# A change to a kernel

A Trainium2 kernel in raw Bass. Each change is traced through the code before it is run; then its result is given, and at the end why.

## The inputs

From the reference program:

~~~python
D_MODEL = 1024
BATCH = 1
SEQ = 1024
DEPTH = 1
GRID_W = 64
CTX_LEN = 256
N_MOD = 6
DIFF_HEADS = 4
DIFF_DH = 64
DIFF_VD = 2 * DIFF_DH
ATTN_WIDTH = DIFF_HEADS * DIFF_VD
HY_WIDTH = D_MODEL - ATTN_WIDTH
HY_ORDER = 2
HY_DIRS = 2
HY_EMB_DIM = 33
HY_BANDS = (HY_EMB_DIM - 1) // 2
HY_FILTER_ORDER = 64
HY_DECAY_TARGET = 1e-2
HY_FAST_DECAY_PCT = 0.3
HY_SLOW_DECAY_PCT = 1.5
Q_COLS = DIFF_HEADS * 2 * DIFF_DH
K_COLS = Q_COLS
V_COLS = ATTN_WIDTH
HY_COLS = (HY_ORDER + 1) * HY_WIDTH
IN_COLS = Q_COLS + K_COLS + V_COLS + HY_COLS
MIX_WIDTH = ATTN_WIDTH + HY_WIDTH
D_FF = 2816
SHORT_CONV = 3
ROPE_BASE = 10000.0
QBLOCK = 128
EPS = 1e-6
F32 = jnp.float32
CHUNK = 64
LEFT_CHUNKS = 8
HEAD_DIM = 64
N_HEADS_A = 8
N_HEADS_B = 8
WIDTH_A = N_HEADS_A * HEAD_DIM
WIDTH_B = N_HEADS_B * HEAD_DIM
MAX_REL = 128
N_REL = 2 * MAX_REL + 1
QUERY_BLOCK = 128
CONV_WIDTH = 3
IN_WIDTH = 3 * WIDTH_A + 3 * WIDTH_B + 2 * D_MODEL
_drawn_inputs = setup_inputs
def setup_inputs(seed=0):
    out = dict(first_inputs(seed))
    for name, value in second_inputs(seed + 1).items():
        if name != "x":
            out[name + "_2"] = value
    return out
def setup_inputs(seed=0):
    import zlib
    import numpy as np
    out = dict(_drawn_inputs(seed))
    spreads = {}
    factors = {'b_mod': 3.11,
     'norm_mix': 8.0,
     'norm_ffn': 8.0,
     'lam_q1': 8.0,
     'lam_k1': 8.0,
     'lam_q2': 5.138,
     'lam_k2': 22.221,
     'subln': 8.0,
     'hy_conv_b': 5.324,
     'hy_freq': 8.0,
     'hy_norm': 8.0,
     'ffn_conv_b': 8.0,
     'norm1_g_2': 5.795,
     'q_norm_g_2': 8.0,
     'k_norm_g_2': 8.0,
     'rel_bias_2': 6.343,
     'norm2_g_2': 3.804,
     'ffn_conv_b_2': 7.855}
    for name, (base, spread) in spreads.items():
        noise = np.random.default_rng([zlib.crc32(name.encode()), seed]).standard_normal(out[name].shape)
        drawn = base * np.exp(spread * noise) if base else spread * noise
        out[name] = __import__('jax').numpy.asarray(drawn.astype(out[name].dtype))
    for name, factor in factors.items():
        out[name] = (out[name] * factor).astype(out[name].dtype)
    return out
~~~

## The kernel

This version passes the check below. Parts that the changes do not touch are left out, as marked.

~~~python
from contextlib import ExitStack
import math
import numpy as np
import concourse.bass as bass
from concourse import mybir
F32 = mybir.dt.float32
F32R = mybir.dt.float32r
ALU = mybir.AluOpType
ACT = mybir.ActivationFunctionType
AX = mybir.AxisListType
DFF = 2816
NF = DFF // 128
# ... lines 13 to 81 left out
    def mark(self, *key):
        self.count += self.by
        assert self.final or key not in self.value, key
        assert not self.final or self.value[key] == self.count, key
        self.value[key] = self.count
        return self.sem, self.by
    def at(self, *key):
        assert not self.final or key in self.value, key
        return self.sem, self.value.get(key, self.by)
# ... lines 91 to 95 left out
    def then_inc(self, *a):
        return self
# ... lines 98 to 104 left out
    def wait_ge(self, sem, value):
        if self.seen.get(id(sem), 0) < value:
            self.seen[id(sem)] = value
            self.x.wait_ge(sem, value)
# ... lines 109 to 228 left out
    before = j - 2 if k.sched[j - 2][2] in PRODUCTS else None
# ... lines 230 to 312 left out
def take(k, e, name, i):
# ... lines 314 to 342 left out
def pe_start(k, e):
    s, PS, H = k.start, k.PS, k.H
    P = k.pairs_start
    free = {b: [] for b in range(8)}
# ... lines 347 to 352 left out
    free[6] = [s.act.at("lam")]
# ... lines 354 to 363 left out
        free[b] = [s.dve.at("arg", i, 0)]
# ... lines 365 to 374 left out
        free[b] = free[b + 1] = [s.dve.at("hw", o, mt)]
    def mod(n):
        j, u, _ = take(k, e, "wmod", n)
# ... lines 378 to 390 left out
        free[6], free[7] = [s.act.at("mod", o)], [s.dve.at("modc", o)]
    def transform(o, i):
        part, ft = i // 4, i % 4
        j, uh, ul = take(k, e, ("fcos", "fsin")[part], ft)
# ... lines 395 to 417 left out
    for i in range(8):
# ... lines 419 to 429 left out
        elif i == 1:
            e.wait_ge(*s.dve.at("rx_inv"))
            for t in range(10):
# ... lines 433 to 436 left out
                x = e.matmul(PS[:, bx, blk(t % 4)], k.ident[0:10, t:t + 1].to_broadcast([10, 128]), rx_rows(k), start=True, stop=True, skip_group_check=True)
# ... lines 438 to 702 left out
    before = k.slots_qkv[key][1]
# ... lines 704 to 709 left out
def pe_qkv(k, e, free):
# ... lines 711 to 726 left out
    free[6], free[7] = [k.start.act.at("mod", 1)], [k.start.dve.at("modc", 1)]
    held = {}
    for u_ in range(4):
        j, uh, ul = take(k, e, "wqkv", 8 + u_)
# ... lines 731 to 742 left out
    for n, u_ in enumerate((1, 2, 3, 0)):
        if u_ == 0:
            j, *held[0] = take(k, e, "wqkv", 8)
# ... lines 746 to 755 left out
    free[0], free[1] = [s.dve.at("vc")], [s.act.at("vc")]
# ... lines 757 to 762 left out
        free[6] = [s.dve.at("rsin", n, h)]
# ... lines 764 to 768 left out
    for n in range(8):
        j, uh, ul = take(k, e, "wqkv", n)
# ... lines 771 to 777 left out
        free[b] = free[b + 1] = [s.act.at("rope", n)]
# ... lines 779 to 788 left out
    for n in range(12):
        j, uh, ul = take(k, e, "whyp", n)
# ... lines 791 to 797 left out
        free[b] = free[b + 1] = [s.dve.at("hy", n, 1)]
# ... lines 799 to 802 left out
    free[7] = [s.dve.at("modx")]
# ... lines 804 to 932 left out
        before = k.slots_qkv[key][1]
# ... lines 934 to 986 left out
def pe_att1(k, e, free):
# ... lines 988 to 991 left out
    def scores(j):
        h, t = j // 8, j % 8
        e.wait_ge(*k.in_head[h % 2].at(h, 2))
        for c, (a, b) in enumerate(CHUNKS):
            for m in range(2):
                claim(3 * m + c)
                r = slice(64 * m, 64 * m + 64)
                x = e.matmul(PS[:, 3 * m + c, 0:b - a], k.q1[r, h % 2, blk(t)], k.k1[r, h % 2, a:b], start=True, stop=True)
                free[3 * m + c] = [s.act.at("exp", j, m)]
                if c == 2:
                    x.then_inc(*s.pe.mark("s", j, m))
    def turn(j, c):
        claim(6)
        e.wait_ge(*s.dve.at("w", j))
        n = 4 if c < 2 else 2
        for q in range(n):
            x = e.transpose(PS[:, 6, blk(q)], k.E1[:, j % 2, 0, blk(4 * c + q)], k.ident[:, :])
        x.then_inc(*s.pe.mark("turn", j, c))
        free[6] = [(s.dve if c else s.act).at("turn", j, c)]
    def values_of(g, kbs):
        if kbs[0] == 0:
            claim(7)
        for j in (2 * g, 2 * g + 1):
            for c in range(3):
                e.wait_ge(*(s.dve if c else s.act).at("turn", j, c))
# ... lines 1017 to 1021 left out
    def norms(g):
# ... lines 1023 to 1027 left out
        if g:
            e.wait_ge(*s.pool.at("r", g - 1))
            for t in range(2):
                i = 2 * (g - 1) + t
                x = e.matmul(PS[:, 7, blk(t)], k.fac1[:, 1, i:i + 1].to_broadcast([128, 128]), k.ident[:, :], start=True, stop=True)
            free[7] = [s.act.at("r", g - 1)]
        x.then_inc(*s.pe.mark("norms", g))
    scores(0)
    for j in range(37):
        if j + 1 < 32:
            scores(j + 1)
        if j < 32:
            turn(j, 0)
# ... lines 1041 to 1045 left out
        if j < 32:
            turn(j, 1)
        if 2 <= j < 34:
            values_of(g, [8, 9] if j % 2 else [0, 1, 2, 3, 4])
        if j < 32:
            turn(j, 2)
    return free
def act_att1(k, e):
# ... lines 1054 to 1058 left out
    def exponents(j, m):
        sj = j % 2
        if j >= 2:
            e.wait_ge(*(s.pe.at("turn", j - 2, 2) if m == 0 else s.dve.at("w", j - 2)))
# ... lines 1063 to 1065 left out
    def turn(j):
        g = j // 2
        if g >= 2:
            e.wait_ge(*s.pe.at("pv", g - 2))
        e.wait_ge(*s.pe.at("turn", j, 0))
        e.activation(k.WT1[:, g % 2, 0:4, blk(j % 2)], PS[:, 6, :].rearrange("p (k n) -> p k n", k=4), ACT.Copy).then_inc(*s.act.mark("turn", j, 0))
# ... lines 1072 to 1093 left out
    for j in range(38):
# ... lines 1095 to 1098 left out
        if j < 32:
            turn(j)
# ... lines 1101 to 1105 left out
def dve_att1(k, e):
# ... lines 1107 to 1125 left out
    def turn(j, c):
        g = j // 2
        if g >= 2:
            e.wait_ge(*s.pe.at("pv", g - 2))
        n = 4 if c < 2 else 2
        e.wait_ge(*s.pe.at("turn", j, c))
        e.tensor_copy(k.WT1[:, g % 2, 4 * c:4 * c + n, blk(j % 2)], PS[:, 6, 0:128 * n].rearrange("p (k n) -> p k n", k=n)).then_inc(*s.dve.mark("turn", j, c))
    def squares_of(g):
        at = blk(g, 2)
# ... lines 1135 to 1140 left out
    for j in range(36):
# ... lines 1142 to 1146 left out
        if j < 32:
            turn(j, 1)
            turn(j, 2)
# ... lines 1150 to 1173 left out
def pe_hyena(k, e, free):
# ... lines 1175 to 1178 left out
    for o in range(2):
        for c, banks in [(0, range(6)), (1, range(6)), (2, range(6)), (0, (6, 7)), (1, (6, 7)), (2, (6, 7)), (3, range(8))]:
            e.wait_ge(*s.dve.at("plus", o, c))
            e.wait_ge(*(s.pool.at("minus", 0, c) if o == 0 and c < 3 else s.dve.at("minus", o, c)))
            for b in banks:
                claim(b)
                x = e.transpose(PS[:, b, blk(c)], mirror_slot(k, c)[:, blk(b)], k.ident[:, :])
                if c == 3:
                    x.then_inc(*s.pe.mark("turn", o, 3, b))
            if c < 3 and banks[-1] == 7:
                x.then_inc(*s.pe.mark("turn", o, c))
        for b in range(8):
            free[b] = [s.dve.at("p_lo", o, b)]
        for ft in range(8):
            j, uh, ul = take(k, e, "dfwd", ft)
# ... lines 1194 to 1204 left out
        for ft in range(whole):
            j, uh, ul = take(k, e, "dinv", ft)
# ... lines 1207 to 1216 left out
        for c in range(4):
# ... lines 1218 to 1220 left out
            for ft, pm in order:
                if ft not in held:
                    held[ft] = take(k, e, "dinv", ft)
# ... lines 1224 to 1233 left out
def act_hyena(k, e):
# ... lines 1235 to 1237 left out
    for o in range(2):
        for b in range(8):
# ... lines 1240 to 1242 left out
            e.wait_ge(*s.pe.at("turn", o, 3, b))
# ... lines 1244 to 1360 left out
def pool_hyena(k, e):
# ... lines 1362 to 1364 left out
    def load_k(o, ft):
        q = ft % 2
        e.wait_ge(*(s.dve.at("q", o, ft - 2) if ft >= 2 else s.pe.at("turn", o, 2) if ft == 0 else s.pe.at("turn", o, 3, 7)))
# ... lines 1368 to 1390 left out
def sp_hyena(k, e):
# ... lines 1392 to 1395 left out
    e.wait_ge(*k.att1.pe.at("turn", 31, 2))
# ... lines 1397 to 1411 left out
def pe_halves(k, e, O, free):
# ... lines 1413 to 1426 left out
    for n in range(O.begun):
        j, *u = take(k, e, O.units, n)
# ... lines 1429 to 1439 left out
        elif n == 1:
            e.wait_ge(*k.hyena.dve.at("norm_inv"))
            for h in range(2):
                claim(6 + h)
                for b in range(4):
                    x = e.matmul(PS[:, 6 + h, blk(b)], k.ident[0:4, b:b + 1].to_broadcast([4, 128]), k.rh[:, blk(h)], start=True, stop=True, skip_group_check=True)
                x.then_inc(*s.pe.mark("hy_spread", h))
                free[6 + h] = [k.hyena.dve.at("out", h, 3)]
    for t, (n, h) in enumerate(O.seq):
        if O.starts(t) and n not in held or t >= 6:
            j, *u = take(k, e, O.units, n)
# ... lines 1451 to 1472 left out
def half_spread(k, e, O, free, h):
    e.wait_ge(*O.s.dve.at("norm_inv", h))
    for t in range(4):
        x = e.matmul(k.PS[:, 6 + h, blk(t)], k.ident[0:4, t:t + 1].to_broadcast([4, 128]), k.rn[:, h, :], start=True, stop=True, skip_group_check=True)
# ... lines 1477 to 1642 left out
def pe_up(k, e, F, free):
# ... lines 1644 to 1648 left out
        free[b] = [up_left(F, x, i)]
# ... lines 1650 to 1655 left out
    def pre1(i):
        j, uh, ul = take(k, e, F.up, i)
# ... lines 1658 to 1664 left out
    free = half_sum(k, e, O, free, 1)
    pre1(1)
    free = half_spread(k, e, O, free, 1)
# ... lines 1668 to 2014 left out
        free[d] = [s.dve.at("x", "m3", d)]
# ... lines 2016 to 2040 left out
    before = {"m2": "m1", "m5": "m7", "m4": "m6"}.get(x)
# ... lines 2042 to 2142 left out
        free[b] = [s.dve.at("fac", h, 2 if w else 1)]
# ... lines 2144 to 2212 left out
def pe_values(k, e, F, h, free):
    s, PS, H = k.proj2, k.PS, k.H
    for vs in range(2):
        for u_ in range(4):
            j, uh, ul = take(k, e, "proj2", 32 + 4 * vs + u_)
# ... lines 2218 to 2356 left out
    before = k.slots_proj2[key][1]
# ... lines 2358 to 2360 left out
    sl, before = k.slots_proj2[key]
# ... lines 2362 to 2390 left out
        free[2] = [s.dve.at("m", i)]
    free = pe_values(k, e, F, 0, free)
    free = pe_values(k, e, F, 1, free)
# ... lines 2394 to 2516 left out
    br, p, s = n // 4, n % 4, n % 2
    if n >= 2:
        e.wait_ge(*k.att2.pe.at("pv", 4 * (n - 2) + 3))
    at = k.in_pair[s]
# ... lines 2521 to 2566 left out
        if i == NP2 - 8:
            for n in P2[6]:
                e.wait_ge(*s.dve.at("n", n))
            for h in range(2):
                e.wait_ge(*k.st_res[h].at(k.mid, 7))
            load_x(0)
            load_x(1)
    for vs in range(2):
        for i in range(4):
            e.wait_ge(*k.st_ev[k.slots_proj2["v", vs, i][0]].at("proj2", "v", vs, i))
    for m in range(16):
        e.wait_ge(*k.st_ev[k.slots_proj2["n", m][0]].at("proj2", "n", m))
    e.wait_ge(*s.pe.at("m6", NP2 - 1))
    load_queries(k, e, 0)
    load_pair(k, e, 0)
    load_queries(k, e, 1)
    e.wait_ge(*s.pe.at("m7", NP2 - 1))
    load_bias(k, e, 0)
    e.wait_ge(*s.dve.at("x", 7, 1))
    e.dma_start(k.d_x[7], k.xs[:, 1, :]).then_inc(*k.st_xs[1].mark(7))
    store(NP2 - 1)
def load_bias(k, e, p):
    h = slice(2 * p, 2 * p + 2)
    e.dma_start(k.B[:, h, :], k.A["bias2"][h].rearrange("h p n -> p h n")).then_inc(*k.in_bias[p].mark(p))
def bias_edges(k, e, p, signal):
    h = slice(2 * p, 2 * p + 2)
    e.wait_ge(*k.in_bias[p].at(p))
    e.memset(k.B[0:64, h, 576:640], -1e30).then_inc(*signal.mark("bias", p, 0))
    e.memset(k.B[64:128, h, 0:64], -1e30).then_inc(*signal.mark("bias", p, 1))
def sp_proj2(k, e):
    load_weights(k, e, k.unit_proj2 + 15)
    for h in range(2):
        e.wait_ge(*k.mid.dve.at("o", 7, h))
    e.dma_start(k.mask2[:, :], k.A["mask2"][:, :]).then_inc(*k.in_mask.mark(0))
    load_weights(k, e, k.unit_branch + 2)
    e.wait_ge(*k.att2.act.at("exp", 2, 1))
NS = 6
UNITS = [(br, p, t) for br in range(2) for p in range(4) for t in range(8)]
NU = len(UNITS)
NG = NU // 2
def span(br, t):
    lo = max(0, t - 4) if br == 0 else 0
    return lo, (t + 1 - lo) * 128
def slot(u, hh):
    return (2 * u + hh) % NS
def score_at(u):
    return 512 * (u % 2) if span(UNITS[u][0], UNITS[u][2])[1] <= 512 else 0
def scores_of(k, u, hh):
    n = span(UNITS[u][0], UNITS[u][2])[1]
    return k.two(2 * hh)[:, score_at(u):score_at(u) + n]
def turns_att2():
    out, n = [], 0
    for br, p, t in UNITS:
        m, unit = span(br, t)[1] // 128, []
        for c in range(0, m, 4):
            w = min(4, m - c)
            for heads in (((0, 1),) if w <= 2 else ((0,), (1,))):
                unit.append((heads, c, w, 4 + n % 2, "dve" if br and len(unit) % 2 else "act"))
                n += 1
        out.append(unit)
    return out
def turn_out(k, u, x):
    (br, p, t), (heads, c, w, b, eng) = UNITS[u], k.turns_att2[u][x]
    lo = span(br, t)[0]
    n = len(heads)
    src = k.PS[:, b, 0:n * w * 128].rearrange("p (h k n) -> p h k n", h=n, k=w)
    return k.WT2[:, u // 2 % 2, heads[0]:heads[0] + n, lo + c:lo + c + w, blk(t % 2)], src
def turned(k, u, x):
    return (k.att2.dve if k.turns_att2[u][x][4] == "dve" else k.att2.act).at("turn", u, x)
def slot_free(k, e, u, hh):
    j = 2 * u + hh - NS
    if j >= 0:
        e.wait_ge(*k.att2.pe.at("turn", j // 2, len(k.turns_att2[j // 2]) - 1))
def value_sums(g):
    br, p, t = UNITS[2 * g]
    kbs = range(max(0, t - 4) if br == 0 else 0, t + 2)
    cols = {kb: slice(128 if kb > t else 0, 128 if br == 0 and kb == t - 4 else 256) for kb in kbs}
    return [(kb, cols[kb]) for kb in [t] + [kb for kb in kbs if kb != t]]
def pe_att2(k, e, free):
    s, PS = k.att2, k.PS
# ... lines 2647 to 2653 stand in the diff
        e.wait_ge(*k.in_pair[pn % 2].at(pn, 1))
# ... lines 2655 to 2672 stand in the diff
        for x in xs:
            if x >= len(k.turns_att2[u]):
                continue
            heads, c, w, b, eng = k.turns_att2[u][x]
            claim(b)
            for i, hh in enumerate(heads):
                e.wait_ge(*(s.act.at("exp", u, hh) if br == 0 else s.pool.at("w", u, hh)))
                src = k.E2 if br == 0 else k.Sc
                for q in range(w):
                    y = e.transpose(PS[:, b, blk(w * i + q)], src[:, slot(u, hh), blk(c + q)], k.ident[:, :])
            y.then_inc(*s.pe.mark("turn", u, x))
            free[b] = [turned(k, u, x)]
    def values_of(g, half):
        br, p, t = UNITS[2 * g]
        pn, b = 4 * br + p, 6 + g % 2
        sums = value_sums(g)
        m = len(sums) // 2
        if half == 0:
            for u in (2 * g, 2 * g + 1):
                for x in range(len(k.turns_att2[u])):
                    e.wait_ge(*turned(k, u, x))
            claim(b)
        for i, (kb, cols) in list(enumerate(sums))[m * half:m + m * half]:
            for hh in range(2):
                r = slice(64 * hh, 64 * hh + 64)
                x = e.matmul(PS[r, b, cols], k.v2[:, pn % 2, kb, r], k.WT2[:, g % 2, hh, kb, cols], start=(i == 0), stop=(i == 2 * m - 1),
                             skip_group_check=True)
        if half == 0:
            return
        free[b] = [s.dve.at("o", g) if br == 0 else s.dve.at("o_lo", g)]
        if br == 0:
            e.wait_ge(*s.dve.at("inv", 2 * g + 1))
            for i in range(2):
                for hh in range(2):
                    c = 2 * hh + i
                    x = e.matmul(PS[64 * hh:64 * hh + 64, b, blk(2 + i)], k.rr[:, g % 2, c:c + 1].to_broadcast([128, 64]), k.ident[:, :],
                                 start=True, stop=True, skip_group_check=True)
        x.then_inc(*s.pe.mark("pv", g))
# ... lines 2711 to 2724 stand in the diff
    st, E, Sc = k.st2, k.E2, k.Sc
    def exponents(u, hh):
        br, p, t = UNITS[u]
        n, sl = span(br, t)[1], slot(u, hh)
        if br == 0:
            ev = E[:, sl, 0:n]
            e.wait_ge(*s.dve.at("max", u, hh))
            if u >= 3:
                e.wait_ge(*s.dve.at("inv", u - 3))
            e.activation(ev, ev, ACT.Exp, bias=st[:, sl, 0:1], accum_out=st[:, sl, 1:2]).then_inc(*s.act.mark("exp", u, hh))
            return
        z = scores_of(k, u, hh)
        slot_free(k, e, u, hh)
        e.wait_ge(*s.pe.at("s", u, hh))
        e.activation(E[:, sl, 0:n], z, ACT.Sigmoid, scale=-1.0).then_inc(*s.act.mark("keep", u, hh))
        e.wait_ge(*s.dve.at("biased", NU // 2 - 1, 1))
        e.activation(Sc[:, sl, 0:n], z, ACT.Sigmoid).then_inc(*s.act.mark("take", u, hh))
    def turn(u, xs):
        for x in xs:
            if x < len(k.turns_att2[u]) and k.turns_att2[u][x][4] == "act":
                to, src = turn_out(k, u, x)
                if u == 0:
                    after(e, *k.st_ev)
                if u >= 4:
                    e.wait_ge(*s.pe.at("pv", u // 2 - 2))
                e.wait_ge(*s.pe.at("turn", u, x))
                e.activation(to, src, ACT.Copy).then_inc(*s.act.mark("turn", u, x))
    def factors(g):
        e.wait_ge(*s.pe.at("pv", g))
        if g:
            e.wait_ge(*s.dve.at("o_lo", g - 1))
        e.activation(k.Rb2[:, :], PS[:, 6 + g % 2, 256:512], ACT.Copy).then_inc(*s.act.mark("r", g))
    def high(g):
        br, p, t = UNITS[2 * g]
        if br == 0:
            e.wait_ge(*s.dve.at("o", g))
            src = k.Rb2[:, :]
        else:
            e.wait_ge(*s.pe.at("pv", g))
            src = PS[:, 6 + g % 2, 0:256]
        e.activation(H[:, 0, 4 * br + p, blk(t // 2, 256)], src, ACT.Copy).then_inc(*s.act.mark("o_hi", g))
    for hh in range(2):
        exponents(0, hh)
    for u in range(NU + 4):
        soon = u + 1 < NU and UNITS[u + 1][0] == 0
        later = u + 2 < NU and UNITS[u + 2][0] == 1
        if soon:
            exponents(u + 1, 0)
        if later:
            exponents(u + 2, 0)
        if u < NU:
# ... lines 2776 to 2785 stand in the diff
            high((u - 5) // 2)
        if u >= 4 and u % 2 == 0 and u - 4 < NU and UNITS[u - 4][0] == 1:
            high(u // 2 - 2)
def dve_att2(k, e):
    s, PS, H = k.att2, k.PS, k.H
    st, E, B = k.st2, k.E2, k.B
    e.wait_ge(*k.proj2.pe.at("m4", NP2 - 1))
    def biased(u, hh):
        br, p, t = UNITS[u]
        if u == 2:
            after(e, *k.st_xs)
        n, sl = span(br, t)[1], slot(u, hh)
        ev = E[:, sl, 0:n]
        slot_free(k, e, u, hh)
        e.wait_ge(*(s if p else k.proj2).dve.at("bias", p, 1))
        e.wait_ge(*s.pe.at("s", u, hh))
        e.tensor_tensor(ev, scores_of(k, u, hh), B[:, 2 * p + hh, 640 - n:640], ALU.add).then_inc(*s.dve.mark("biased", u, hh))
        e.wait_ge(*s.dve.at("biased", u, hh))
        e.tensor_reduce(st[:, sl, 0:1], ev, AX.X, ALU.max, negate=True).then_inc(*s.dve.mark("max", u, hh))
    def inverse(u):
        g = u // 2
        if g >= 2:
            e.wait_ge(*s.pe.at("pv", g - 2))
        for hh in range(2):
            sl, c = slot(u, hh), 2 * hh + u % 2
            e.wait_ge(*s.act.at("exp", u, hh))
            x = e.reciprocal(k.rr[:, g % 2, c:c + 1], st[:, sl, 1:2])
            if hh:
                x.then_inc(*s.dve.mark("inv", u))
    def left(u, hh):
# ... lines 2816 to 2822 stand in the diff
                to, src = turn_out(k, u, x)
                if u >= 4:
                    e.wait_ge(*s.pe.at("pv", u // 2 - 2))
                e.wait_ge(*s.pe.at("turn", u, x))
                e.tensor_copy(to, src).then_inc(*s.dve.mark("turn", u, x))
    def scale(g):
        e.wait_ge(*s.act.at("r", g))
        e.tensor_tensor(k.Rb2[:, :], PS[:, 6 + g % 2, 0:256], k.Rb2[:, :], ALU.mult).then_inc(*s.dve.mark("o", g))
    def low(g):
        br, p, t = UNITS[2 * g]
        at = blk(t // 2, 256)
        src = k.Rb2[:, :] if br == 0 else PS[:, 6 + g % 2, 0:256]
        e.wait_ge(*s.act.at("o_hi", g))
        e.tensor_tensor(H[:, 1, 4 * br + p, at], src, H[:, 0, 4 * br + p, at].bitcast(F32), ALU.subtract).then_inc(*s.dve.mark("o_lo", g))
    for u in range(2):
        for hh in range(2):
            biased(u, hh)
    for u in range(NU + 4):
        if u < NU and UNITS[u][0] == 0:
            inverse(u)
        if u in (5, 12, 20):
            bias_edges(k, e, (5, 12, 20).index(u) + 1, s.dve)
        if u + 2 < NU and UNITS[u + 2][0] == 0:
            for hh in range(2):
                biased(u + 2, hh)
        scan = u + 1 < NU and UNITS[u + 1][0] == 1
        if scan:
            left(u + 1, 0)
        if u < NU:
            turn(u, (0, 1))
        if scan:
            left(u + 1, 1)
        if u < NU:
            turn(u, (2, 3))
        if u >= 4 and u % 2 == 0 and u - 4 < NU:
            (scale if UNITS[u - 4][0] == 0 else low)(u // 2 - 2)
        if u >= 4 and u % 2 == 1 and UNITS[u - 5][0] == 0:
            low((u - 5) // 2)
def load_queries(k, e, g):
    br, p, t = UNITS[2 * g]
    if g >= 2:
        e.wait_ge(*k.att2.pe.at("s", 2 * (g - 2) + 1, 1))
    e.dma_start(k.q2[:, g % 2, :], k.d_qk2[8 * br + p][:, blk(t // 2, 256)]).then_inc(*k.in_q[g % 2].mark(g))
def pool_att2(k, e):
    s, E, Sc = k.att2, k.E2, k.Sc
    for u in range(NU + 2):
        if u % 2 == 0 and u // 2 + 2 < NG:
            load_queries(k, e, u // 2 + 2)
        if u == 2:
            load_pair(k, e, 1)
        if u in (2, 4, 6):
            load_bias(k, e, u // 2)
        if u >= 10 and u % 8 == 2 and u // 8 + 1 < 8:
            load_pair(k, e, u // 8 + 1)
        if u + 1 < NU and UNITS[u + 1][0] == 1:
            n = span(1, UNITS[u + 1][2])[1]
            for hh in range(2):
                sl = slot(u + 1, hh)
                tk = Sc[:, sl, 0:n - 1]
                e.wait_ge(*s.dve.at("left", u + 1, hh))
                e.wait_ge(*s.act.at("take", u + 1, hh))
                e.tensor_tensor(tk, tk, E[:, sl, 1:n], ALU.mult).then_inc(*s.pool.mark("w", u + 1, hh))
def att2_ready(k, br, q, h):
    return k.att2.dve.at("o_lo", 4 * (4 * br + q) + 2 * h + 1)
def pe_branch(k, e, free):
    s, PS, H = k.branch, k.PS, k.H
    def claim(b):
        for x in free[b]:
            e.wait_ge(*x)
    for n in range(8):
        j, uh, ul = take(k, e, "br", n)
        for br in range(2):
            b = 2 * ((2 * n + br) % 4)
            for h in range(2):
                claim(b + h)
                for q in range(4):
                    e.wait_ge(*att2_ready(k, br, q, h))
                    w = blk(4 * br + q)
                    x = mm3(e, PS[:, b + h, :], uh[:, w], ul[:, w], H[:, 0, 4 * br + q, blk(h, 512)], H[:, 1, 4 * br + q, blk(h, 512)], q == 0, q == 3)
            x.then_inc(*s.pe.mark("br", n, br))
# ... lines 2903 to 2936 left out
        for br in range(2):
# ... lines 2938 to 2952 left out
    free = pe_start(k, e)
    free = pe_qkv(k, e, free)
    free = pe_att1(k, e, free)
    free = pe_hyena(k, e, free)
    free = pe_halves(k, e, k.O1, free)
    free = pe_up(k, e, k.F1, free)
    free = pe_down(k, e, k.F1, free)
    free = pe_proj2(k, e, k.F1, free)
    free = pe_att2(k, e, free)
    free = pe_branch(k, e, free)
    free = pe_halves(k, e, k.O2, free)
    free = pe_up(k, e, k.F2, free)
# ... lines 2965 to 3022 left out
def build(nc, A, OUT):
    with ExitStack() as ctx:
# ... lines 3025 to 3061 left out
        def keep(name, shape, dt=F32):
# ... lines 3063 to 3066 left out
        k.H = keep("H", [128, 2, 8, 1024], F32R)
        k.HL = keep("HL", [128, N_HL, 2, 1024], F32R)
        k.RAW = keep("RAW", [128, N_RAW, 1024])
        k.small = keep("small", [128, NSMALL])
        k.ident, k.ones, k.pick = keep("ident", [128, 128]), keep("ones", [128, 128]), keep("pick", [128, 20])
        k.modx, k.modc, k.gsc = keep("modx", [128, 48]), keep("modc", [128, 16]), keep("gsc", [128, 40])
        k.lamb, k.csl, k.sg, k.lt = keep("lamb", [128, 8]), keep("csl", [128, 8, 2]), keep("sgc", [128, 16]), keep("lt", [64, 2])
# ... lines 3074 to 3304 left out
~~~

## The check

Each version is built for the chip and then run in the instruction-level simulator with its race detector on. The run must end, and the outputs must be finite and agree with the reference within bounds. A version can fail by a data race, a semaphore race, a deadlock, NaN or inf, wrong values, a read of memory that it has not written, or a refusal by the build. The simulator fills memory that was never written with NaN and refuses most reads of bytes that still belong to an earlier tile.

## Change 1, to the kernel above

~~~diff
--- before.py
+++ after.py
@@ -2647,7 +2647,7 @@
     def claim(b):
         for x in free[b]:
             e.wait_ge(*x)
-    def scores(u):
+    def scores(u, heads=(0, 1)):
         br, p, t = UNITS[u]
         lo, n = span(br, t)
         pn, g, at = 4 * br + p, u // 2, score_at(u)
@@ -2655,18 +2655,18 @@
         e.wait_ge(*k.in_q[g % 2].at(g))
         for a in range(0, n, 512):
             w = min(512, n - a)
-            for hh in range(2):
+            for hh in heads:
                 b, r = 2 * hh + (at + a) // 512, slice(64 * hh, 64 * hh + 64)
                 claim(b)
                 x = e.matmul(PS[:, b, 0:w], k.q2[r, g % 2, blk(t % 2)], k.k2[r, pn % 2, lo * 128 + a:lo * 128 + a + w],
                              start=True, stop=br == 0 or a + w < n)
-                free[b] = [s.dve.at("biased", u, hh) if br == 0 else s.act.at("take", u, hh)]
+                free[b] = [s.dve.at("biased", u, hh) if br == 0 else s.dve.at("left", u, hh) if a + w == n else s.act.at("take", u, hh)]
                 if br == 0 and a + w == n:
                     x.then_inc(*s.pe.mark("s", u, hh))
         if br:
             e.wait_ge(*k.proj2.act.at("mask"))
             c = at + n - 128
-            for hh in range(2):
+            for hh in heads:
                 e.matmul(PS[:, 2 * hh + c // 512, c % 512:c % 512 + 128], k.identr[:, :], k.maskr[:, :], start=False, stop=True).then_inc(*s.pe.mark("s", u, hh))
     def turn(u, xs):
         br, p, t = UNITS[u]
@@ -2711,14 +2711,19 @@
     scores(0)
     scores(1)
     for u in range(NU + 2):
-        if u + 2 < NU:
+        later = u + 2 < NU and UNITS[u + 2][0] == 1
+        if u + 2 < NU and not later:
             scores(u + 2)
         if u < NU:
             turn(u, (0, 1))
+        if later:
+            scores(u + 2, (0,))
         if u >= 2:
             values_of((u - 2) // 2, u % 2)
         if u < NU:
             turn(u, (2, 3))
+        if later:
+            scores(u + 2, (1,))
     return free
 def act_att2(k, e):
     s, PS, H = k.att2, k.PS, k.H
@@ -2776,10 +2781,10 @@
             turn(u, (0, 1))
         if soon:
             exponents(u + 1, 1)
+        if u < NU:
+            turn(u, (2, 3))
         if later:
             exponents(u + 2, 1)
-        if u < NU:
-            turn(u, (2, 3))
         if u >= 4 and u % 2 == 0 and UNITS[u - 4][0] == 0:
             factors(u // 2 - 2)
         if u >= 4 and u % 2 == 1 and UNITS[u - 5][0] == 0:
@@ -2816,7 +2821,9 @@
         n, sl = span(1, UNITS[u][2])[1], slot(u, hh)
         keep = E[:, sl, 0:n][:, ::-1]
         e.wait_ge(*s.act.at("keep", u, hh))
-        e.tensor_tensor_scan(keep, keep, keep, 1.0, ALU.mult, ALU.bypass).then_inc(*s.dve.mark("left", u, hh))
+        e.wait_ge(*s.act.at("take", u, hh))
+        unused = scores_of(k, u, hh)[:, n - 1:n].to_broadcast([128, n])
+        e.tensor_tensor_scan(keep, keep, unused, 1.0, ALU.mult, ALU.bypass).then_inc(*s.dve.mark("left", u, hh))
     def turn(u, xs):
         for x in xs:
             if x < len(k.turns_att2[u]) and k.turns_att2[u][x][4] == "dve":
~~~

### Trace

1. The diff, in order.
 - `scores(u, heads=(0, 1))`: both `hh` loops run over `heads`; PSUM banks 0 to 3.
 - `free[b]` for br 1: `left(u, hh)` on the DVE semaphore for the last chunk, `take(u, hh)` otherwise.
 - PE main loop: br 1 score units split by head. Head 0 goes after `turn(u, (0, 1))`, head 1 after `turn(u, (2, 3))`.
 - ACT main loop: `turn(u, (2, 3))` now precedes `exponents(u + 2, 1)`.
 - DVE `left`: extra wait on `take`; second input becomes one PSUM column broadcast to n.

2. Which banks? `score_at(u)` is 512*(u%2) when n <= 512, else 0. With br 1:
 - u=32 (n=128): head 0 in bank 0, head 1 in bank 2.
 - u=33 (n=256): banks 1 and 3.
 - u=35 (n=512): banks 1 and 3.
 - u=36 (n=640): banks 0, 1 and 2, 3, with the last chunk in 1 and 3.
 - u=63 (n=1024): the same two pairs.
The new column is `scores_of(k, u, hh)[:, n - 1:n]`, PSUM column at+n-1. For u=33 this is 512+255, bank 1; for u=36 it is 639, bank 1; for u=63 it is 1023, bank 1. Each lies in the bank of the chunk with `a + w == n`.

3. Can PE overwrite that column while DVE reads it? The last chunk's bank carries `left(u, hh)` in `free`. Unit 34 claims bank 0 against left(32, 0). Unit 36 claims bank 0 against left(34, 0) and bank 1 against left(35, 0). Unit 37 claims bank 0 against take(36, 0) and bank 1 against left(36, 0). Unit 40 claims bank 0 against take(39, 0), a bank that left(39, 0) never reads; unit 41 claims bank 1 against left(39, 0). Every rewrite of a column is held.

4. The last bank no longer names `take`. Could PE overwrite what ACT still reads? `left` has `e.wait_ge(*s.act.at("take", u, hh))` before it, so `left` completing implies `take` completed. `keep` reads the same bank, is earlier on ACT's strict FIFO, and is also waited on by `left`. Ordered.

5. Can DVE and ACT, or DVE and PE, be in one bank × quadrant at once? The Trainium skill's PSUM page raises an error even for two reads. `left(u, hh)` waits for `take(u, hh)`, ACT's last read of that unit's score. The next ACT read of that bank needs `s` of a later unit, which needs the claim on `left`. Between two small units the neighbour sits in the other bank; for large units PE may refill bank 2*hh after `take`, while `left` touches 2*hh+1. The mask matmul goes to bank (at+n-128)//512, the last chunk's bank, and its `s` increment precedes `keep`. Turns use banks 4 and 5, values 6 and 7. No overlap.

6. Is the operand legal and written? The in1 column is fp32 PSUM written by the chunk matmul and the mask matmul, ordered through `s`, then `take`. The skill's PSUM page allows VectorE one tensor input from PSUM; here in0 is SBUF `E` and in1 is PSUM, so exactly one. Step 0 reads do not meet the write-dtype rule, since the output stays in SBUF. `[128, 1]` to `[128, n]` has the same shape as `keep`. With two SBUF inputs gone, the quadrant rule does not arise. `op1` is `ALU.bypass`: the earlier call used `keep` there and had to deliver a running product, so in1's value does not enter.

7. Is accumulation still right with the heads split? For each head, the last chunk runs with `stop` False, and its mask matmul follows in the same `scores` call with `start=False`. Nothing else writes banks 0 to 3 between. For u=36 the first chunk (bank 0) closes itself. Right.

8. Deadlock at a middle trip, u=40. ACT starts with `exponents(42, 0)`, before `turn(40, (0, 1))`, and waits for s(42, 0). PE now issues that after turn(40, 0..1). Does PE need an ACT eviction of unit 40 first? Banks alternate as 4+n%2, so a turn claims the eviction of the turn two earlier. Turns x=0 and x=1 therefore claim turns of earlier units, evicted in earlier trips. They wait for w(40, *), made by Pool in trip 39 from left(40, *) (DVE trip 39) and take(40, *) (ACT trip 38). So s(42, 0) arrives once bank 0 is free of left(40, 0). No cycle.

9. Second half, u=46 (unit t=6, four turns). PE turn x=2 claims the eviction of x=0 by ACT, which follows `exponents(48, 0)`, whose s(48, 0) PE issued before. Turn x=3 claims x=1's eviction on DVE, behind only left(47, 0), needing keep and take of (47, 0) from ACT trip 45. Then scores(48, (1,)) claims bank 2, whose holder is take(47, 1), ACT trip 45. For u=44, scores(46, (1,)) needs left(45, 1) for bank 3, DVE trip 44 ahead of `turn(44, (2, 3))`. ACT now does turn(u, (2, 3)) before `exponents(u + 2, 1)`, and neither needs the other. It closes.
 Had the ACT swap been absent, `exponents(u + 2, 1)` would have waited for scores issued after turn x=3; that alone needs no later ACT eviction either.

10. `values_of` now precedes head 1's scores. In trip u even, g=(u-2)/2 waits for turns of u-2 and u-1, all evicted by trip u-1. It claims o or o_lo of g-2: `scale` or `low` runs on DVE in trip 2g = u-2. The tail of DVE trip u, `low(u//2 - 2)`, waits for `o_hi`, after `exponents(u + 2, 1)` on ACT; that needs only left(u+1, 1) and DVE turn x=1, both earlier in DVE's trip. `high` waits for pv(u/2-2), PE trip u-1. Closed.

11. The crossover, u=30: ACT runs exponents(31, 0), (32, 0), turn(30, 0..1), exponents(31, 1), turn(30, 2), exponents(32, 1). s(32, 0) waits on bank 0 through biased(31, 0), DVE trip 29, and PE's turn(30) needs exp(30, *), ACT trip 29. take(32, 0) waits for biased(31, 1), DVE trip 29. `scale(13)` in DVE trip 30 waits for r(13), after exponents(32, 1), whose scores follow values_of(14, 0) with claim o(12), DVE trip 28. At u=31 left(32, *) has its takes from ACT trip 30.

12. Slots and loads. `slot_free` for unit u+2 waits for the last PE turn of u-1, in the previous trip; that turn waited on w(u-1), the last reader of E there. `load_queries` waits for s(2*(g-2)+1, 1): head 1 still comes after head 0 on PE, and matmuls complete in order, so it covers both reads of `q2`. Pool in even trip u waits for s(u+1, 1), issued in PE trip u-1, which needs only w(u-1). Pool made that in trip u-2. Ordered.

13. Semaphores: each (unit, head) still marks `s`, `keep`, `take` and `left` once; order on each engine changed, and waits resolve by name. At the last trip, u=61 scores unit 63; `later` is false at 62 and 63, so every unit is scored once. `free` handed to `pe_branch` holds left(63) and take(63), both emitted by the loops.

14. Weighing: no fault emerged. The riskiest access is the PSUM broadcast read in `left`; it closes by the `left` entry in `free[b]` together with the added `take` wait. The residue is whether the builder accepts a mixed SBUF and PSUM pair in the scan, on which the Trainium skill names no refusal for one PSUM input. The forecast is a pass.

Verdict before the run: it passes the check (chance of passing: 90 in 100).

### Result

The version passed the check. It also gave the right result on a Trainium2 chip.

## Why change 1 passed

A near version deadlocked:

~~~text
DeadlockException: Deadlock detected!
simulate(): machine quiescent with 27 timeline(s) still parked — deadlock:
  core 0 I-10547: parked on SemWait { wait: SyncWait { sync_type: semaphore, id: 134, ant_name: Some("att2_dve_out"), wait_mode: sem_ge_imm, wait_value: Some(205), wait_reg: None }, receive_overhead_ns: 29 }
  core 0 I-19821: parked on SemWait { wait: SyncWait { sync_type: semaphore, id: 132, ant_name: Some("att2_sums"), wait_mode: sem_ge_imm, wait_value: Some(166), wait_reg: None }, receive_overhead_ns: 7 }
[cut]
~~~

From that version to this one:

~~~diff
--- before.py
+++ after.py
@@ -2648,5 +2648,5 @@
         for x in free[b]:
             e.wait_ge(*x)
-    def scores(u):
+    def scores(u, heads=(0, 1)):
         br, p, t = UNITS[u]
         lo, n = span(br, t)
@@ -2656,5 +2656,5 @@
         for a in range(0, n, 512):
             w = min(512, n - a)
-            for hh in range(2):
+            for hh in heads:
                 b, r = 2 * hh + (at + a) // 512, slice(64 * hh, 64 * hh + 64)
                 claim(b)
@@ -2667,5 +2667,5 @@
             e.wait_ge(*k.proj2.act.at("mask"))
             c = at + n - 128
-            for hh in range(2):
+            for hh in heads:
                 e.matmul(PS[:, 2 * hh + c // 512, c % 512:c % 512 + 128], k.identr[:, :], k.maskr[:, :], start=False, stop=True).then_inc(*s.pe.mark("s", u, hh))
     def turn(u, xs):
@@ -2712,12 +2712,17 @@
     scores(1)
     for u in range(NU + 2):
-        if u + 2 < NU:
+        later = u + 2 < NU and UNITS[u + 2][0] == 1
+        if u + 2 < NU and not later:
             scores(u + 2)
         if u < NU:
             turn(u, (0, 1))
+        if later:
+            scores(u + 2, (0,))
         if u >= 2:
             values_of((u - 2) // 2, u % 2)
         if u < NU:
             turn(u, (2, 3))
+        if later:
+            scores(u + 2, (1,))
     return free
 def act_att2(k, e):
@@ -2777,8 +2782,8 @@
         if soon:
             exponents(u + 1, 1)
+        if u < NU:
+            turn(u, (2, 3))
         if later:
             exponents(u + 2, 1)
-        if u < NU:
-            turn(u, (2, 3))
         if u >= 4 and u % 2 == 0 and UNITS[u - 4][0] == 0:
             factors(u // 2 - 2)
~~~

The weak place is PE order against DVE order. A last-chunk bank is freed by `left(u, hh)`. On DVE, `left(u + 1, 1)` stands behind `turn(u, (0, 1))`, which waits for PE's transposes of unit u.

The near version issued both heads of `scores(u + 2)` before those transposes. Small units alternate banks, so the first clash is at u=34. `scores(36)` covers 640 columns and claims bank 3 against `left(35, 1)`, while unit 34 has a DVE eviction, x=1.

The marks recount to the message. DVE value 205 is `left(35, 1)`. PE value 166 is `turn(34, 1)`, with both `s(36, hh)` marks counted before it. PE waits for DVE's 205, and DVE waits for PE's 166. The message names no pair of keys; the counts supply them.

Here `turn(u, (0, 1))` precedes `scores(u + 2, (0,))`, and `scores(u + 2, (1,))` ends the trip. Head 0 needs `left(u + 1, 0)`, which DVE runs before its turn; head 1 needs a `left` whose preceding turn already has its transposes. The rule comes from the code: each engine's queue meets its waits in order. The ACT swap does not take part in this pair; its separate need was not run.

The trace in hindsight. The forecast was right. Step 9 decided it, with `left(45, 1)` and head 1 scored last; the trace ranked the PSUM read riskier than this ordering.
Step 8, "Turns x=0 and x=1": unit 40 has one turn, x=0.
Step 10, "needs only left(u+1, 1) and DVE turn x=1": PE's x=2 also claims ACT's eviction of x=0, and `scores(48, (1,))` claims `take(47, 1)`.
Step 12, "needs only w(u-1)": `scores(u + 1, (1,))` also claims its banks, for instance bank 3 against `left(44, 1)` for unit 45 (u=44).
Step 13, "order on each engine changed": DVE and Pool keep theirs; `keep`, `take` and `left` are marked for br 1 alone.
The simulator and chip results settle step 14's doubt about the mixed SBUF and PSUM scan.

To carry over. When a PSUM bank's release moves to a later instruction on another engine, list what stands before that instruction on its queue, and check that the claiming engine issues everything those entries wait for before it claims the bank.
